# A change to a kernel

A Trainium2 kernel in raw Bass. Each change is traced through the code before it is run; then its result is given, and at the end why.

## The inputs

From the reference program:

~~~python
D_MODEL = 1024
BATCH = 1
SEQ = 512
DEPTH = 2
DEC_BATCH = 1
DEC_SEQ = 64
PAST_LEN = 512
CHUNK = 64
Q_BLOCK = 128
HEAD_DIM = 64
N_HEADS = (3 * D_MODEL // 4) // HEAD_DIM
MIX_WIDTH = N_HEADS * HEAD_DIM
MEM_WIDTH = D_MODEL // 4
N_MEM_HEADS = MEM_WIDTH // HEAD_DIM
N_MEM = 256
D_FF = -(-8 * D_MODEL // (3 * 256)) * 256
N_FOX = (DEPTH + 1) // 2
N_SB = DEPTH // 2
FOX_IN = 3 * MIX_WIDTH + N_HEADS + MEM_WIDTH
SB_IN = 3 * MIX_WIDTH + MEM_WIDTH
EPS = 1e-6
SCALE = HEAD_DIM ** -0.5
kernel_name = "fox_stickbreak_memory_streaming_step"
_drawn_inputs = setup_inputs
def setup_inputs(seed: int = 0) -> dict:
    key = jax.random.key(seed)
    ks = jax.random.split(key, 24)
    nrm = lambda k, shape, s=1.0: jax.random.normal(k, shape, jnp.float32) * s
    return {
        "x_prompt": nrm(ks[0], (BATCH, SEQ, D_MODEL)),
        "x_sample": nrm(ks[1], (DEC_BATCH, DEC_SEQ, D_MODEL)),
        "mem_prompt": nrm(ks[2], (BATCH, N_MEM, D_MODEL)),
        "cache_fox_k": nrm(ks[3], (N_FOX, DEC_BATCH, PAST_LEN, N_HEADS, HEAD_DIM)),
        "cache_fox_v": nrm(ks[4], (N_FOX, DEC_BATCH, PAST_LEN, N_HEADS, HEAD_DIM)),
        "cache_fox_logf": jax.nn.log_sigmoid(2.0 + nrm(ks[5], (N_FOX, DEC_BATCH, PAST_LEN, N_HEADS))),
        "cache_sb_k": nrm(ks[6], (N_SB, DEC_BATCH, PAST_LEN, N_HEADS, HEAD_DIM)),
        "cache_sb_v": nrm(ks[7], (N_SB, DEC_BATCH, PAST_LEN, N_HEADS, HEAD_DIM)),
        "cache_mem_k": nrm(ks[8], (DEPTH, DEC_BATCH, N_MEM, N_MEM_HEADS, HEAD_DIM)),
        "cache_mem_v": nrm(ks[9], (DEPTH, DEC_BATCH, N_MEM, N_MEM_HEADS, HEAD_DIM)),
        "g_mix": 1.0 + nrm(ks[10], (DEPTH, D_MODEL), 0.02),
        "w_in_fox": nrm(ks[11], (N_FOX, D_MODEL, FOX_IN), D_MODEL ** -0.5),
        "b_f": 2.0 + nrm(ks[12], (N_FOX, N_HEADS), 0.5),
        "w_in_sb": nrm(ks[13], (N_SB, D_MODEL, SB_IN), D_MODEL ** -0.5),
        "g_mem": 1.0 + nrm(ks[14], (DEPTH, D_MODEL), 0.02),
        "w_mem_kv": nrm(ks[15], (DEPTH, D_MODEL, 2 * MEM_WIDTH), D_MODEL ** -0.5),
        "w_out": nrm(ks[16], (DEPTH, MIX_WIDTH + MEM_WIDTH, D_MODEL), (MIX_WIDTH + MEM_WIDTH) ** -0.5),
        "g_ffn": 1.0 + nrm(ks[17], (DEPTH, D_MODEL), 0.02),
        "w_gate_up": nrm(ks[18], (DEPTH, D_MODEL, 2 * D_FF), D_MODEL ** -0.5),
        "w_down": nrm(ks[19], (DEPTH, D_FF, D_MODEL), D_FF ** -0.5),
        "g_final": 1.0 + nrm(ks[20], (D_MODEL,), 0.02),
    }
def setup_inputs(seed=0):
    import zlib
    import numpy as np
    out = dict(_drawn_inputs(seed))
    spreads = {}
    factors = {'g_mem': 2.76, 'g_ffn': 2.871, 'g_final': 8.632, 'cache_sb_k': 8.0, 'cache_sb_v': 3.172}
    for name, (base, spread) in spreads.items():
        noise = np.random.default_rng([zlib.crc32(name.encode()), seed]).standard_normal(out[name].shape)
        drawn = base * np.exp(spread * noise) if base else spread * noise
        out[name] = __import__('jax').numpy.asarray(drawn.astype(out[name].dtype))
    for name, factor in factors.items():
        out[name] = (out[name] * factor).astype(out[name].dtype)
    return out
~~~

## The kernel

This version passes the check below. Parts that the changes do not touch are left out, as marked.

~~~python
from contextlib import ExitStack
import concourse.bass as bass
import concourse.mybir as mybir
import numpy as np
from concourse.alu_op_type import AluOpType as ALU
F32 = mybir.dt.float32
F32R = mybir.dt.float32r
BF16 = mybir.dt.bfloat16
ACT = mybir.ActivationFunctionType
AX = mybir.AxisListType.X
P = 128
D_MODEL = 1024
SEQ = 512
DEC = 64
# ... lines 15 to 17 left out
HEADS = 12
# ... lines 19 to 24 left out
TOK = DEC + SEQ
HALF = TOK // 2
KT = D_MODEL // P
FT = D_FF // P
PAIRS = HEADS // 2
MEM_PAIRS = MEM_HEADS // 2
QT = SEQ // P
MB = N_MEM // P
KEYS_S = PAST + DEC
SLAB = KT * P
IN_TILES = 2 + 3 * PAIRS
OUT_TILES = KT
GU_TILES = 2 * FT
CHUNKS = (6, 8, 8)
CHUNK0 = (0, 6, 14)
OUT_PAIRS = KT // 2
PRODUCTS = 7
LAYER_UNITS = FT + len(CHUNKS) * OUT_PAIRS
LAYER_PRODUCTS = LAYER_UNITS * PRODUCTS
RING = 3
QCOLS = 4 * P
MKV_TILES = 4
MKV_SLABS = DEPTH * MKV_TILES
# ... lines 48 to 54 stand in the diff
SPARE = range(2, MKV_SLABS)
X_BESIDE = ((), (), (0, 1), (2,), (3,), (4,), (5,), (6, 7))
def at_least(eng, sem, value):
    if not (isinstance(value, int) and value <= 0):
        eng.wait_ge(sem, value)
def build(nc, x_t, mem_t, w_mkv, w_in, w_f, w_out, w_gu, w_dn, gains, b_f, ck, cv, clf, cmk, cmv,
# ... lines 61 to 67 left out
    gain = sb("gain", [P, 7 * KT])
# ... lines 69 to 77 left out
    eps = sb("eps", [P, 1])
# ... lines 79 to 82 left out
    at = lambda name, shape, dt=F32: sb(name, shape, dt, region)
# ... lines 84 to 100 left out
    o_hi = at("o_hi", [P, KT, TOK], F32R)
    o_lo = at("o_lo", [P, KT, TOK], F32R)
    w1_raw = at("w1_raw", [P, 2, SLAB])
    w1_hi = [at(f"w1_hi{i}", [P, SLAB], F32R) for i in range(2)]
    w1_lo = [at(f"w1_lo{i}", [P, SLAB], F32R) for i in range(2)]
# ... lines 106 to 134 left out
    f_new = sb("f_new", [P, 8, HALF])
# ... lines 136 to 145 left out
    psum = lambda name, shape: ctx.enter_context(nc.psum_tensor(name, shape, F32))
    acc = psum("acc", [P, 2, 2, 512])
    score = psum("score", [P, 2, 512])
    turned = psum("turned", [P, 512])
    out_ps = psum("out_ps", [P, 512])
    sem = lambda name: ctx.enter_context(nc.semaphore(name))
# ... lines 152 to 161 left out
    slab_done = sem("slab_done")
    acc_free = sem("acc_free")
# ... lines 164 to 175 left out
    cache_in = [sem(f"cache_in{i}") for i in range(2)]
    cum_in = [sem(f"cum_in{i}") for i in range(2)]
# ... lines 178 to 183 stand in the diff
    sq_added = sem("sq_added")
    rstd_made = sem("rstd_made")
# ... lines 186 to 200 left out
    gained = sem("gained")
    x7_summed = sem("x7_summed")
    x7_hi_made = sem("x7_hi_made")
    x7_lo_made = sem("x7_lo_made")
    kept = sem("kept")
    gate_summed = sem("gate_summed")
    gated = sem("gated")
    silu_made = sem("silu_made")
    gate_made = [sem(f"gate_made{i}") for i in range(2)]
    up_made = sem("up_made")
    prod_made = [sem(f"prod_made{i}") for i in range(2)]
    f_summed = sem("f_summed")
    tail_summed = sem("tail_summed")
    fhi_made = sem("fhi_made")
    flo_made = sem("flo_made")
# ... lines 216 to 219 left out
    sums_made = sem("sums_made")
    dhi_made = sem("dhi_made")
    plain_lo = sem("plain_lo")
    sum_lo = sem("sum_lo")
    d_done = sem("d_done")
    x_added = sem("x_added")
# ... lines 226 to 230 left out
    def raw(s, par, cols=SLAB):
# ... lines 232 to 240 left out
    def halves(tile):
        return tile.rearrange("p (h c) -> p h c", h=2)
# ... lines 243 to 253 left out
        def __init__(self, layer, half, par, mem=False, tiles=(), spread=(0,) * UNITS, fill=0, last=False, counts=None,
                     offset=0):
# ... lines 256 to 314 left out
        last = Call(layer, ATTNS // 2 - 1, 1, False, [(IN_TILES - 1, "v"), (IN_TILES, "o"), (IN_TILES + 1, "o")],
                    (2, 2, 1, 1, 3, 1, 1, 1, 0) + (1,) * 7, last=True, counts=(5, 7, 7), offset=3)
# ... lines 317 to 324 left out
    class Unit:
        def __init__(self, index):
# ... lines 327 to 339 left out
            self.k, self.odd = divmod(at, 2)
            self.pairs = count // 2
            self.tail = self.gate and at == count - 1
            self.tile = CHUNK0[self.chunk] + self.odd * self.pairs + self.k
            self.before_chunk = (self.index - at) * PRODUCTS
# ... lines 345 to 358 stand in the diff
    def gate_of(h):
        return ffn_b[:, 1 + h, :]
    def copied(u, s):
# ... lines 362 to 370 stand in the diff
        return summed(u, r)
    def f_base(layer, chunk):
        return sum(3 * n // 2 + 3 for n in CHUNKS) * layer + sum(3 * n // 2 + 3 for n in CHUNKS[:chunk])
    def f_count(u, k, block):
        base = f_base(u.layer, u.chunk) + 3 * k
        if block < 2:
            return base + 1
        if k == u.pairs - 1:
            return base + 2 + TAIL_BLOCKS.index(block)
        return base + (2 if block < 4 else 3)
    def f_done(u):
        return f_base(u.layer, u.chunk) + 3 * u.k
    def f_sums(u):
        return u.layer * sum(3 * n // 2 - 2 for n in CHUNKS) + sum(3 * n // 2 - 2 for n in CHUNKS[:u.chunk]) \
            + 3 * u.k + u.odd
    X7_LOWS = 2 * QT - 1 + len(TAIL_BLOCKS)
# ... lines 387 to 394 left out
        def slab(s, par, src, cols=SLAB):
# ... lines 396 to 436 left out
        for layer in range(DEPTH):
# ... lines 438 to 498 left out
        for i, cols in enumerate((slice(HALF, TOK), slice(0, HALF))):
# ... lines 500 to 507 left out
    def _(pool):
        def low(s, par, cols=SLAB):
# ... lines 510 to 542 left out
        for layer in range(DEPTH):
            s0 = layer_slab(layer)
# ... lines 545 to 552 left out
            def plain(u, r):
                n = u.index * PRODUCTS + r
                pool.wait_ge(dhi_made, n + 1)
                pool.tensor_tensor(d_lo[:, n % RING, 0:u.cols], weight(u, r),
                                   d_hi[:, n % RING, 0:u.cols].bitcast(F32), ALU.subtract).then_inc(plain_lo, 1)
# ... lines 558 to 586 stand in the diff
                    pool.wait_ge(wlo_made, s0 + IN_TILES + 3)
                else:
# ... lines 589 to 613 stand in the diff
    @block.tensor
    def _(pe):
        def passes(s, par, k, hi, lo, out, first, last):
# ... lines 617 to 619 left out
            for n, (w, a) in enumerate(parts):
                for h, (c0, c1) in enumerate(cuts):
                    mm = pe.matmul(out[h][:, 0:c1 - c0], w[:, k * P:(k + 1) * P], a[:, c0:c1],
# ... lines 623 to 626 left out
        def begin(s, t):
            pe.wait_ge(wlo_made, s + 1)
            at_least(pe, acc_free, t - 1)
        def product(s, t, par, out, hi, lo, before=None):
            begin(s, t)
            for k in range(KT):
                if before is not None:
                    before(k)
                mm = passes(s, par, k, hi[:, k, :], lo[:, k, :], out, k == 0, k == KT - 1)
            mm.then_inc(slab_done, 1)
# ... lines 637 to 702 left out
        def turn_blocks(n, tile, blocks, beside=None):
# ... lines 704 to 808 left out
        for layer in range(DEPTH):
            s0, t0 = layer_slab(layer), layer_tile(layer)
# ... lines 811 to 815 left out
            if layer == 0:
                pe.wait_ge(wf_lo_made, 1)
                pe.wait_ge(score_free, LAYER_USE[layer] + 2)
                for h in range(2):
                    for k in range(KT):
                        parts = ((wf_hi, xg_hi), (wf_hi, xg_lo), (wf_lo, xg_hi))
                        for n, (w, a) in enumerate(parts):
                            mm = pe.matmul(score[0:HEADS, h, 0:HALF], w[:, k * HEADS:(k + 1) * HEADS],
                                           a[:, k, h * HALF:(h + 1) * HALF],
                                           start=(k == 0 and n == 0), stop=(k == KT - 1 and n == 2))
                    mm.then_inc(score_ready, 1)
# ... lines 827 to 829 left out
            calls(pe, layer, attention)
            so, to = s0 + IN_TILES, t0 + IN_TILES
# ... lines 832 to 838 stand in the diff
                                 skip_group_check=True)
            def mean_half(u, h):
                use = attn_use(layer, ATTNS) + h
                if h == 0:
                    pe.wait_ge(sq_added, (KT - 1) * (2 * layer + 2))
                pe.wait_ge(score_free, use)
                pe.matmul(score[:, 1 - u.index % 2, 0:HALF], mean, sumsq[:, h * HALF:(h + 1) * HALF],
                          start=True, stop=True).then_inc(score_ready, 1)
            pe.wait_ge(score_free, attn_use(layer, ATTNS))
            for prev, u, nxt in layer_units(layer):
                before_prev = units[u.index - 2] if u.at > 1 else None
                for r in range(PRODUCTS):
                    n, bank, f = u.index * PRODUCTS + r, u.bank(r), F_OF[r]
# ... lines 852 to 858 stand in the diff
                        else:
                            pe.wait_ge(x_added, (before_prev.d + 1) * PRODUCTS)
                    elif r == 0 and prev is not None:
                        pe.wait_ge(score_free, attn_use(layer, ATTNS) + 2)
                    elif r == 1 and prev is None:
                        pe.wait_ge(acc_free, to + OUT_TILES)
# ... lines 865 to 881 stand in the diff
                    for k in range(u.kts):
                        if u.gate and prev is None:
                            pe.wait_ge(x7_lo_made, x7_count(layer, k, f))
                        if not u.gate and u.m == 0 and k in (0, u.kts - 1):
                            pe.wait_ge(flo_made, f_count(u, k if k else u.kts - 2, f))
                        hi, lo = (w[:, n % RING, k * P:(k + 1) * P] for w in (d_hi, d_lo))
                        a_hi, a_lo = (x7_hi, x7_lo) if u.gate else (f_hi, f_lo)
                        for i, (w, a) in enumerate(((hi, a_hi), (hi, a_lo), (lo, a_hi))):
# ... lines 890 to 897 stand in the diff
        mean_of(0, sumsq[:, :], True, False)
        mean_of(0, work_c[:, 0, :], False, False)
# ... lines 900 to 902 left out
    def _(act):
        def high(s, par, cols=SLAB):
# ... lines 905 to 910 left out
        def factor(use, width=TOK):
# ... lines 912 to 916 left out
        def split_x(norm, m, g):
            if norm:
                last = units[norm // 2 * LAYER_UNITS - OUT_PAIRS + m // 2].d
                act.wait_ge(x_added, last * PRODUCTS + 6 + m % 2)
            if g is not None:
                act.activation(xg_hi[:, m, :], x[:, m, :], ACT.Copy,
                               scale=gain[:, g * KT + m:g * KT + m + 1]).then_inc(xhi_made, 1)
            square(norm, m, m)
        def square(norm, t, m):
            if t > 2:
                act.wait_ge(sq_added, (KT - 1) * norm + t - 2)
            out = sumsq[:, :] if t == 0 else work_c[:, t % 2, :]
            act.activation(out, x[:, m, :], ACT.Square).then_inc(sq_made, 1)
# ... lines 930 to 1055 left out
        for layer in range(DEPTH):
            s0 = layer_slab(layer)
# ... lines 1058 to 1073 left out
            def d_high(u, r):
                n = u.index * PRODUCTS + r
# ... lines 1076 to 1082 stand in the diff
                else:
                    act.wait_ge(sums_made, sum_count(u, r))
                act.activation(d_hi[:, n % RING, 0:u.cols], weight(u, r), ACT.Copy).then_inc(dhi_made, 1)
# ... lines 1086 to 1119 stand in the diff
                if sums:
                    act.wait_ge(f_summed, f_sums(u) + sums)
                if u.k == 0 and not u.odd:
# ... lines 1123 to 1133 stand in the diff
                for m, h, added in blocks:
                    cols = slice(h * HALF, (h + 1) * HALF)
                    act.wait_ge(x_added, base + added)
                    act.wait_ge(sq_added, (KT - 1) * 2 * DEPTH + m - 2)
                    act.activation(work_c[:, m % 2, cols], x[:, m, cols], ACT.Square).then_inc(sq_made, 1)
            def rstd_half(h):
                out = rstd[:, h * HALF:(h + 1) * HALF]
                act.wait_ge(score_ready, attn_use(layer, ATTNS) + h + 1)
                act.activation(out, score[:, 1 - units[layer * LAYER_UNITS].index % 2, 0:HALF], ACT.Ln, bias=eps[:, :]) \
                    .then_inc(score_free, 1)
                act.drain()
# ... lines 1145 to 1213 stand in the diff
                    high(layer_slab(layer + 1) + t, t)
                if down and u.m == 0:
                    act.preload_act_table_set("natural_log_exp_and_others")
                if u.gate:
                    silu(u, 1)
            if layer < DEPTH - 1:
# ... lines 1220 to 1226 stand in the diff
            act.activation(out, (turned if h else score[:, 0, :])[:, 0:HALF], ACT.Ln, bias=eps[:, :])
            act.drain()
            act.activation(out, out, ACT.Exp, scale=-0.5).then_inc(rstd_made, 1)
    @block.vector
    def _(dve):
        def x_low(norm, m, g):
            dve.wait_ge(xhi_made, KT * (norm // 2) + m + 1)
            dve.scalar_tensor_tensor(out=xg_lo[:, m, :], in0=x[:, m, :],
                                     scalar=gain[:, g * KT + m:g * KT + m + 1],
                                     in1=xg_hi[:, m, :].bitcast(F32), op0=ALU.mult,
                                     op1=ALU.subtract).then_inc(xlo_made, 1)
# ... lines 1238 to 1284 left out
        def queries(slab, tpar, par, scale, stick=False):
# ... lines 1286 to 1387 left out
        for layer in range(DEPTH):
# ... lines 1389 to 1410 left out
            queries(s0 + 1, 1, 1, -SCALE).then_inc(qkv_ready, 1)
            dve.drain()
            dve.sem_inc(acc_free, 1)
            calls(dve, layer, attention)
# ... lines 1415 to 1442 stand in the diff
                                  ALU.subtract).then_inc(x7_lo_made, 1)
            def d_sum(u, s):
                a11, a21, a12, a22 = copy_room(u)
                if s == 0:
                    dve.wait_ge(a21_copied, u.index + 1)
                    dve.wait_ge(a22_in[u.index % 2], 16 * (u.index // 2 + 1))
                    dve.tensor_tensor(copied(u, 1), a21, a22, ALU.add).then_inc(sums_made, 1)
                elif s == 1:
                    dve.wait_ge(sums_made, u.index * 4 + 1)
                    dve.tensor_tensor(copied(u, 2), copied(u, 1), a11, ALU.subtract).then_inc(sums_made, 1)
                elif s == 2:
                    dve.tensor_tensor(copied(u, 3), a11, a21, ALU.subtract).then_inc(sums_made, 1)
                else:
                    dve.wait_ge(a12_in, 16 * (u.index + 1))
                    dve.wait_ge(sums_made, u.index * 4 + 3)
# ... lines 1458 to 1460 left out
            def d_low(u, r):
                n = u.index * PRODUCTS + r
                dve.wait_ge(dhi_made, n + 1)
                dve.tensor_tensor(d_lo[:, n % RING, 0:u.cols], weight(u, r),
                                  d_hi[:, n % RING, 0:u.cols].bitcast(F32), ALU.subtract).then_inc(sum_lo, 1)
# ... lines 1466 to 1493 stand in the diff
                dve.wait_ge(gate_made[h], u.g + 1)
                if h:
                    dve.wait_ge(up_made, u.g + 1)
                else:
# ... lines 1498 to 1586 stand in the diff
            for k in range(KT):
                dve.scalar_tensor_tensor(out=x[:, k, cols], in0=x[:, k, cols],
                                         scalar=gain[:, 6 * KT + k:6 * KT + k + 1], in1=rstd[:, cols],
# ... lines 1590 to 1592 left out
    rows, cols = w.shape
# ... lines 1594 to 1676 left out
~~~

## The check

Each version is built for the chip and then run in the instruction-level simulator with its race detector on. The run must end, and the outputs must be finite and agree with the reference within bounds. A version can fail by a data race, a semaphore race, a deadlock, NaN or inf, wrong values, a read of memory that it has not written, or a refusal by the build. The simulator fills memory that was never written with NaN and refuses most reads of bytes that still belong to an earlier tile.

## Change 1, to the kernel above

~~~diff
--- before.py
+++ after.py
@@ -48,7 +48,7 @@
 LAYER_TILES = IN_TILES + OUT_TILES
 LAYER_SLABS = IN_TILES + OUT_TILES
 OUT_ORDER = (0, 4, 1, 5, 2, 6, 3, 7)
-TAIL_BLOCKS = (2, 4, 5, 3, 6)
+TAIL_BLOCKS = (4, 2, 5, 3, 6)
 ATTNS = MEM_PAIRS + PAIRS
 UNITS = 2 * QT + 1
 C_ID, C_MEAN, C_FOX, C_FOXS, C_SBN, C_SBNS, C_END = 0, 128, 256, 384, 448, 576, 640
@@ -178,6 +178,7 @@
     kv_stored = sem("kv_stored")
     mem_stored = sem("mem_stored")
     x_new = sem("x_new")
+    out_half = sem("out_half")
     xhi_made = sem("xhi_made")
     xlo_made = sem("xlo_made")
     sq_made = sem("sq_made")
@@ -345,14 +346,14 @@
         def bank(self, r):
             if r % 2 == 0:
                 return score[:, self.index % 2, 0:HALF]
-            return turned[:, 0:HALF] if r == 1 else out_ps[:, 0:HALF]
+            return (turned if (r == 3) == (self.index % 2 == 0) else out_ps)[:, 0:HALF]
     units = [Unit(index) for index in range(DEPTH * LAYER_UNITS)]
     def layer_units(layer):
         mine = units[layer * LAYER_UNITS:(layer + 1) * LAYER_UNITS]
         return zip([None] + mine[:-1], mine, mine[1:] + [None])
-    PLAIN = (0, 1, 6)
-    F_OF = (0, 2, 4, 1, 5, 3, 6)
-    ADD_TO = ((0, 0), (0, 0), (0, 1), (1, 1), (1, 1), (0, 1), (1, 0))
+    PLAIN = (0, 3, 6)
+    F_OF = (0, 1, 4, 2, 5, 3, 6)
+    ADD_TO = ((0, 0), (1, 1), (0, 1), (0, 0), (1, 1), (0, 1), (1, 0))
     ffn_a, ffn_b = (t[:, :, :].rearrange("p a (h c) -> p (a h) c", h=2) for t in (work_a, work_b))
     def kept_of(n):
         return ffn_a[:, n, :] if n < 4 else ffn_b[:, 0, :]
@@ -362,9 +363,9 @@
         n = (u.index + s) % 4
         return acc[:, n // 2, n % 2, 0:u.cols]
     def summed(u, r):
-        return copied(u, {2: 2, 3: 1, 4: 3, 5: 0}[r])
+        return copied(u, {1: 1, 2: 2, 4: 3, 5: 0}[r])
     def sum_count(u, r):
-        return u.index * 4 + {2: 2, 3: 1, 4: 3, 5: 4}[r]
+        return u.index * 4 + {1: 1, 2: 2, 4: 3, 5: 4}[r]
     def weight(u, r):
         if r in PLAIN:
             return d_raw[:, (0, 2, 3 + u.index % 2)[PLAIN.index(r)], 0:u.cols]
@@ -558,29 +559,32 @@
             def f_low(u, own, src):
                 pool.tensor_tensor(f_lo[:, own, u.k, :], src, f_hi[:, own, u.k, :].bitcast(F32), ALU.subtract) \
                     .then_inc(flo_made, 1)
-            def f_blocks(u):
+            def f_sum(u):
                 pool.wait_ge(prod_made[0], u.g + 1)
                 pool.wait_ge(prod_made[1], u.g + 1)
-                made = f_base(u.layer, u.chunk) + 3 * u.k
-                sums = f_sums(u)
-                if not u.odd:
+                if u.odd:
+                    pool.tensor_tensor(f_new[:, 5:7, :], f_new[:, 4:5, :].to_broadcast([P, 2, HALF]),
+                                       f_new[:, 1:3, :], ALU.subtract).then_inc(f_summed, 1)
+                else:
                     pool.tensor_tensor(f_new[:, 1, :], f_new[:, 2, :], f_new[:, 0, :], ALU.subtract) \
                         .then_inc(f_summed, 1)
-                    pool.wait_ge(fhi_made, made + 1)
+            def f_last_sum(u):
+                pool.wait_ge(f_summed, f_sums(u) + 1)
+                pool.tensor_tensor(f_new[:, 7, :], f_new[:, 3, :], f_new[:, 5, :], ALU.subtract).then_inc(f_summed, 1)
+            def f_first_low(u):
+                made = f_base(u.layer, u.chunk) + 3 * u.k
+                pool.wait_ge(fhi_made, made + u.odd + 1)
+                if u.odd:
+                    f_low(u, slice(2, 4), f_new[:, 3:5, :])
+                else:
                     f_low(u, slice(0, 2), f_new[:, 0:2, :])
-                    return
-                pool.tensor_tensor(f_new[:, 5:7, :], f_new[:, 4:5, :].to_broadcast([P, 2, HALF]), f_new[:, 1:3, :],
-                                   ALU.subtract).then_inc(f_summed, 1)
-                pool.wait_ge(f_summed, sums + 1)
-                pool.tensor_tensor(f_new[:, 7, :], f_new[:, 3, :], f_new[:, 5, :], ALU.subtract).then_inc(f_summed, 1)
-                pool.wait_ge(fhi_made, made + 2)
-                f_low(u, slice(2, 4), f_new[:, 3:5, :])
-                pool.wait_ge(fhi_made, made + 3)
+            def f_last_low(u):
+                pool.wait_ge(fhi_made, f_base(u.layer, u.chunk) + 3 * u.k + 3)
                 f_low(u, slice(4, 7), f_new[:, 5:8, :])
-            def f_tail(u):
+            def f_tail(u, blocks):
                 made = f_base(u.layer, u.chunk) + 3 * u.k + 2
-                for n, own in enumerate(TAIL_BLOCKS):
-                    pool.wait_ge(fhi_made, made + n)
+                for own in blocks:
+                    pool.wait_ge(fhi_made, made + TAIL_BLOCKS.index(own))
                     f_low(u, own, f_new[:, own + 1, :])
             for t in range(OUT_TILES):
                 if t == 2:
@@ -589,25 +593,33 @@
                     low(s0 + IN_TILES + t, t % 2)
                 if t:
                     add_square(2 * layer + 1, t - 1)
-            for r in (0, 1):
-                plain(units[layer * LAYER_UNITS], r)
+            plain(units[layer * LAYER_UNITS], 0)
             add_square(2 * layer + 1, KT - 1)
             for prev, u, nxt in layer_units(layer):
                 last = u.chunk == len(CHUNKS) - 1 and not u.gate
+                gated_before = prev is not None and prev.gate and not prev.tail
                 if prev is not None and prev.tail:
-                    f_tail(prev)
-                elif prev is not None and prev.gate:
-                    f_blocks(prev)
+                    f_tail(prev, (4, 2))
+                elif gated_before:
+                    f_sum(prev)
+                plain(u, 3)
+                if prev is not None and prev.tail:
+                    f_tail(prev, (5, 3, 6))
+                elif gated_before:
+                    if prev.odd:
+                        f_last_sum(prev)
+                    f_first_low(prev)
                 if last and u.m:
                     for n in range(2 * u.m - 2, 2 * u.m):
                         add_square(2 * layer + 2, n)
                 plain(u, 6)
+                if nxt is not None:
+                    plain(nxt, 0)
+                if gated_before and prev.odd:
+                    f_last_low(prev)
                 if last and layer < DEPTH - 1 and u.m >= OUT_PAIRS - 2:
                     t = u.m - OUT_PAIRS + 2
                     low(layer_slab(layer + 1) + t, t)
-                if nxt is not None:
-                    plain(nxt, 0)
-                    plain(nxt, 1)
             if layer < DEPTH - 1:
                 for n in range(KT - 2, KT):
                     add_square(2 * layer + 2, n)
@@ -832,7 +844,13 @@
             for t in range(2, OUT_TILES - 1):
                 product(so + t, to + t, t % 2, banks(t % 2), o_hi, o_lo)
             pe.wait_ge(turned_free, 2 * DEPTH + (layer + 1) * LAYER_ROUNDS)
-            product(so + OUT_TILES - 1, to + OUT_TILES - 1, 1, (turned, out_ps), o_hi, o_lo)
+            begin(so + OUT_TILES - 1, to + OUT_TILES - 1)
+            for h, bank in ((1, out_ps), (0, turned)):
+                for k in range(KT):
+                    for n, (w, a) in enumerate(((w1_hi, o_hi), (w1_hi, o_lo), (w1_lo, o_hi))):
+                        mm = pe.matmul(bank[:, 0:HALF], w[1][:, k * P:(k + 1) * P], a[:, k, h * HALF:(h + 1) * HALF],
+                                       start=(k == 0 and n == 0), stop=(k == KT - 1 and n == 2))
+                mm.then_inc(out_half if h else slab_done, 1)
             def mean_of(h, squares, first, last):
                 bank = turned if h else score[:, 0, :]
                 return pe.matmul(bank[:, 0:HALF], mean, squares[:, h * HALF:(h + 1) * HALF], start=first, stop=last,
@@ -852,7 +870,7 @@
                     if r in PLAIN:
                         pe.wait_ge(plain_lo, u.index * 3 + PLAIN.index(r) + 1)
                     else:
-                        pe.wait_ge(sum_lo, u.index * 4 + r - 1)
+                        pe.wait_ge(sum_lo, u.index * 4 + (r if r < 3 else r - 1))
                     if r == 0 and before_prev is not None:
                         if before_prev.gate:
                             pe.wait_ge(prod_made[0], before_prev.g + 1)
@@ -865,17 +883,17 @@
                     elif r == 1 and prev.gate:
                         pe.wait_ge(gate_made[0], prev.g + 1)
                     elif r == 1:
-                        pe.wait_ge(x_added, prev.d * PRODUCTS + 2)
+                        pe.wait_ge(x_added, prev.d * PRODUCTS + 4)
                     elif r == 3 and prev is not None and prev.gate:
                         pe.wait_ge(prod_made[1], prev.g + 1)
                     elif r == 3 and prev is not None:
                         pe.wait_ge(x_added, prev.d * PRODUCTS + 6)
                     if r in (2, 4, 5, 6) and not u.gate:
-                        pe.wait_ge(x_added, u.d * PRODUCTS + r - 1)
+                        pe.wait_ge(x_added, u.d * PRODUCTS + {2: 1, 4: 3, 5: 2, 6: 5}[r])
                     elif r == 6:
                         pe.wait_ge(up_made, u.g + 1)
                     elif r in (2, 4, 5):
-                        pe.wait_ge(kept, u.g * 3 + {2: 1, 4: 2, 5: 3}[r])
+                        pe.wait_ge(kept, u.g * 3 + {2: 1, 4: 3, 5: 2}[r])
                     if r == 6 and u.index == DEPTH * LAYER_UNITS - 1:
                         pe.wait_ge(sq_added, (KT - 1) * 2 * DEPTH + KT - 3)
                         mean_of(1, sumsq[:, :], True, False)
@@ -890,8 +908,8 @@
                             mm = pe.matmul(bank, w, a[:, f, k, :], start=(k == 0 and i == 0 and r in (0, 1, 3)),
                                            stop=(k == u.kts - 1 and i == 2), skip_group_check=True)
                     mm.then_inc(d_done, 1)
-                    if prev is None and r in (2, 4):
-                        mean_half(u, r // 4)
+                    if prev is None and r in (2, 3):
+                        mean_half(u, r - 2)
         pe.wait_ge(sq_made, KT * 2 * DEPTH + KT + 1)
         mean_of(1, work_c[:, 0, :], False, False)
         mean_of(1, work_c[:, 1, :], False, True).then_inc(score_ready, 1)
@@ -1076,7 +1094,7 @@
                 at_least(act, d_done, n - RING + 1)
                 if r == 0:
                     act.wait_ge(a1_in, 16 * (u.index + 1))
-                elif r == 1:
+                elif r == 3:
                     act.wait_ge(a12_in, 16 * (u.index + 1))
                 elif r == 6:
                     act.wait_ge(a22_in[u.index % 2], 16 * (u.index // 2 + 1))
@@ -1086,34 +1104,42 @@
             def copy_a21(u):
                 act.wait_ge(a1_in, 16 * (u.index + 1))
                 if u.at:
-                    act.wait_ge(sum_lo, (u.index - 1) * 4 + 2)
+                    act.wait_ge(sum_lo, (u.index - 1) * 4 + 1)
                 else:
-                    act.wait_ge(x_new, KT * layer + KT - 1)
+                    act.wait_ge(x_new, (KT + 1) * layer + KT - 1)
                 act.activation(copied(u, 0), d_raw[:, 1, 0:u.cols], ACT.Copy).then_inc(a21_copied, 1)
             def gain_x(t):
                 m, odd = OUT_ORDER[t], t % 2
-                act.wait_ge(x_new, KT * layer + t + 1)
+                act.wait_ge(x_new, (KT + 1) * layer + t + 1)
                 at_least(act, x7_lo_made, layer * X7_LOWS + t - odd)
                 out = f_new[:, 3:5, :] if odd else f_new[:, 0:3:2, :]
                 g = (4 + layer) * KT + m
                 act.activation(out, halves(x[:, m, :]), ACT.Copy, scale=gain[:, g:g + 1]).then_inc(gained, 1)
+            def gain_half(h):
+                m = OUT_ORDER[KT - 1]
+                act.wait_ge(x_new, (KT + 1) * layer + KT + 1 - h)
+                if h:
+                    act.wait_ge(x7_lo_made, layer * X7_LOWS + KT - 2)
+                g = (4 + layer) * KT + m
+                act.activation(f_new[:, 3 + h, :], x[:, m, h * HALF:(h + 1) * HALF], ACT.Copy,
+                               scale=gain[:, g:g + 1]).then_inc(gained, 1)
             def x7_high(t):
                 k, odd = divmod(t, 2)
                 own, src = (slice(2, 7), f_new[:, 3:8, :]) if odd else (slice(0, 2), f_new[:, 0:2, :])
-                act.wait_ge(x7_summed, layer * (KT + 1) + t + 1)
+                act.wait_ge(x7_summed, layer * (KT + 2) + t + 1)
                 act.activation(x7_hi[:, own, k, :], src, ACT.Copy).then_inc(x7_hi_made, 1)
             def x7_tail(own):
-                if own < 4:
-                    act.wait_ge(gained, KT * (layer + 1))
+                if own in (2, 3):
+                    act.wait_ge(gained, (KT + 1) * layer + KT + (own == 2))
                 else:
-                    act.wait_ge(x7_summed, layer * (KT + 1) + KT + own // 6)
+                    act.wait_ge(x7_summed, layer * (KT + 2) + KT + {4: 0, 5: 1, 6: 2}[own])
                 act.activation(x7_hi[:, own, QT - 1, :], f_new[:, own + 1, :], ACT.Copy).then_inc(x7_hi_made, 1)
             def keep(u, n):
-                act.wait_ge(d_done, u.index * PRODUCTS + (1, 3, 4)[n])
-                act.activation(kept_of(n), u.bank((0, 2, 3)[n]), ACT.Copy).then_inc(kept, 1)
+                act.wait_ge(d_done, u.index * PRODUCTS + n + 1)
+                act.activation(kept_of(n), u.bank(n), ACT.Copy).then_inc(kept, 1)
             def silu(u, h):
                 act.wait_ge(gated, u.g * 2 + h + 1)
-                act.activation(u.bank(5 if h else 1), gate_of(h), ACT.Silu).then_inc(silu_made, 1)
+                act.activation(u.bank(5 if h else 3), gate_of(h), ACT.Silu).then_inc(silu_made, 1)
             def f_high(u, own, src, sums):
                 act.wait_ge(prod_made[0], u.g + 1)
                 act.wait_ge(prod_made[1], u.g + 1)
@@ -1123,11 +1149,12 @@
                     at_least(act, d_done, u.before_chunk)
                 act.activation(f_hi[:, own, u.k, :], src, ACT.Copy).then_inc(fhi_made, 1)
             def f_tail(u, own):
-                act.wait_ge(prod_made[0], u.g + 1)
-                if own > 2:
+                if own == 2:
+                    act.wait_ge(prod_made[0], u.g + 1)
+                elif own == 3:
                     act.wait_ge(prod_made[1], u.g + 1)
-                if own > 3:
-                    act.wait_ge(tail_summed, u.layer * 2 * len(CHUNKS) + u.chunk * 2 + (2 if own == 6 else 1))
+                else:
+                    act.wait_ge(tail_summed, (u.layer * len(CHUNKS) + u.chunk) * 3 + own - 3)
                 act.activation(f_hi[:, own, u.k, :], f_new[:, own + 1, :], ACT.Copy).then_inc(fhi_made, 1)
             def last_squares(blocks):
                 base = units[-1].d * PRODUCTS
@@ -1145,69 +1172,67 @@
                 act.activation(out, out, ACT.Exp, scale=-0.5).then_inc(rstd_made, 1)
             act.wait_ge(kv_stored, 32 * PAIRS * (layer + 1))
             first = units[layer * LAYER_UNITS]
-            for t in range(OUT_TILES):
+            for t in range(OUT_TILES - 1):
                 if t < OUT_TILES - 2:
                     high(s0 + IN_TILES + t + 2, t % 2)
                 gain_x(t)
-                if t < OUT_TILES - 1:
-                    square(2 * layer + 1, t, OUT_ORDER[t])
-                    x7_high(t)
-                if t == OUT_TILES - 2:
-                    copy_a21(first)
-                    d_high(first, 0)
-                    d_high(first, 1)
-                    d_high(first, 2)
+                square(2 * layer + 1, t, OUT_ORDER[t])
+                x7_high(t)
+            copy_a21(first)
+            d_high(first, 0)
+            d_high(first, 1)
+            gain_half(1)
+            x7_tail(4)
+            d_high(first, 2)
+            gain_half(0)
             x7_tail(2)
-            x7_tail(4)
             square(2 * layer + 1, KT - 1, OUT_ORDER[KT - 1])
             for own in (5, 3, 6):
                 x7_tail(own)
             for prev, u, nxt in layer_units(layer):
                 down = u.chunk == len(CHUNKS) - 1 and not u.gate
+                tail = prev is not None and prev.tail
+                gated_before = prev is not None and prev.gate and not prev.tail
                 if prev is not None:
                     d_high(u, 2)
-                if prev is not None and prev.tail:
+                if tail:
+                    f_tail(prev, 4)
                     f_tail(prev, 2)
-                    f_tail(prev, 4)
                 if u.gate:
                     keep(u, 0)
                 d_high(u, 3)
-                if prev is not None and prev.tail:
+                if tail:
                     f_tail(prev, 5)
-                elif prev is not None and prev.gate:
-                    if prev.odd:
-                        f_high(prev, slice(2, 4), f_new[:, 3:5, :], 0)
-                    else:
-                        f_high(prev, slice(0, 2), f_new[:, 0:2, :], 1)
+                elif gated_before and prev.odd:
+                    f_high(prev, slice(2, 4), f_new[:, 3:5, :], 0)
+                elif gated_before:
+                    f_high(prev, slice(0, 2), f_new[:, 0:2, :], 1)
+                if u.gate:
+                    keep(u, 1)
+                d_high(u, 4)
+                if tail:
+                    f_tail(prev, 3)
+                    f_tail(prev, 6)
+                if nxt is not None:
+                    copy_a21(nxt)
+                if down and u.m:
+                    split_x(2 * layer + 2, 2 * u.m - 2, 1 if layer == 0 else None)
+                if u.gate:
+                    keep(u, 2)
+                d_high(u, 5)
                 if prev is None:
                     rstd_half(0)
-                d_high(u, 4)
-                if prev is not None and prev.tail:
-                    f_tail(prev, 3)
-                    f_tail(prev, 6)
-                elif prev is not None and prev.gate and prev.odd:
+                if gated_before and prev.odd:
                     f_high(prev, slice(4, 7), f_new[:, 5:8, :], 2)
-                if u.gate and prev is not None:
-                    silu(u, 0)
-                if u.gate:
-                    keep(u, 1)
-                d_high(u, 5)
-                if nxt is not None:
-                    copy_a21(nxt)
-                if u.gate:
-                    keep(u, 2)
+                if down and u.m:
+                    split_x(2 * layer + 2, 2 * u.m - 1, 1 if layer == 0 else None)
+                d_high(u, 6)
                 if prev is None:
                     rstd_half(1)
-                d_high(u, 6)
-                if prev is None:
+                if u.gate:
                     silu(u, 0)
-                if down and u.m:
-                    split_x(2 * layer + 2, 2 * u.m - 2, 1 if layer == 0 else None)
                 if nxt is not None:
                     d_high(nxt, 0)
-                if down and u.m:
-                    split_x(2 * layer + 2, 2 * u.m - 1, 1 if layer == 0 else None)
-                if nxt is not None:
                     d_high(nxt, 1)
                 if down and layer < DEPTH - 1 and u.m >= OUT_PAIRS - 2:
                     t = u.m - OUT_PAIRS + 2
@@ -1220,7 +1245,7 @@
                 for m in range(KT - 2, KT):
                     split_x(2 * layer + 2, m, 1)
             else:
-                last_squares(((KT - 2, 0, 2), (KT - 1, 1, 5), (KT - 2, 1, 6), (KT - 1, 0, 7)))
+                last_squares(((KT - 2, 0, 4), (KT - 1, 1, 5), (KT - 2, 1, 6), (KT - 1, 0, 7)))
         for i, h in enumerate((1, 0)):
             out = rstd[:, h * HALF:(h + 1) * HALF]
             act.wait_ge(score_ready, LAYER_USE[DEPTH] + i + 1)
@@ -1415,28 +1440,39 @@
             def residual(t):
                 m = OUT_ORDER[t]
                 dve.wait_ge(slab_done, s0 + IN_TILES + t + 1)
-                if t < OUT_TILES - 1:
-                    dve.tensor_tensor(halves(x[:, m, :]), acc[:, t % 2, :, 0:HALF], halves(x[:, m, :]),
-                                      ALU.add).then_inc(x_new, 1)
-                else:
-                    for bank, cols in ((turned, slice(0, HALF)), (out_ps, slice(HALF, TOK))):
-                        last = dve.tensor_tensor(x[:, m, cols], bank[:, 0:HALF], x[:, m, cols], ALU.add)
-                    last.then_inc(x_new, 1)
+                dve.tensor_tensor(halves(x[:, m, :]), acc[:, t % 2, :, 0:HALF], halves(x[:, m, :]),
+                                  ALU.add).then_inc(x_new, 1)
                 dve.drain()
                 dve.sem_inc(acc_free, 1)
+            def residual_half(h):
+                out = x[:, OUT_ORDER[KT - 1], h * HALF:(h + 1) * HALF]
+                if h:
+                    dve.wait_ge(out_half, layer + 1)
+                else:
+                    dve.wait_ge(slab_done, s0 + IN_TILES + OUT_TILES)
+                dve.tensor_tensor(out, (out_ps if h else turned)[:, 0:HALF], out, ALU.add).then_inc(x_new, 1)
             def x7_sum(t):
-                dve.wait_ge(gained, KT * layer + t + 1)
+                dve.wait_ge(gained, (KT + 1) * layer + t + 1)
                 if t % 2 == 0:
                     dve.tensor_tensor(f_new[:, 1, :], f_new[:, 2, :], f_new[:, 0, :], ALU.subtract) \
                         .then_inc(x7_summed, 1)
                     return
-                second = dve.tensor_tensor(f_new[:, 5:7, :], f_new[:, 4:5, :].to_broadcast([P, 2, HALF]),
-                                           f_new[:, 1:3, :], ALU.subtract)
-                if t == OUT_TILES - 1:
-                    second.then_inc(x7_summed, 1)
-                    return
+                dve.tensor_tensor(f_new[:, 5:7, :], f_new[:, 4:5, :].to_broadcast([P, 2, HALF]),
+                                  f_new[:, 1:3, :], ALU.subtract)
                 dve.drain()
                 dve.tensor_tensor(f_new[:, 7, :], f_new[:, 3, :], f_new[:, 5, :], ALU.subtract).then_inc(x7_summed, 1)
+            def x7_tail_sum(own):
+                one, two = {4: (4, 1), 5: (4, 2), 6: (3, 5)}[own]
+                if own == 4:
+                    dve.wait_ge(gained, (KT + 1) * layer + KT)
+                elif own == 6:
+                    dve.wait_ge(gained, (KT + 1) * layer + KT + 1)
+                    dve.wait_ge(x7_summed, layer * (KT + 2) + KT)
+                dve.tensor_tensor(f_new[:, own + 1, :], f_new[:, one, :], f_new[:, two, :], ALU.subtract) \
+                    .then_inc(x7_summed, 1)
+            def x7_tail_low(own):
+                dve.wait_ge(x7_hi_made, layer * X7_LOWS + KT + TAIL_BLOCKS.index(own))
+                x7_low(KT - 1, own, f_new[:, own + 1, :])
             def x7_low(t, own, src):
                 k = t // 2
                 dve.tensor_tensor(x7_lo[:, own, k, :], src, x7_hi[:, own, k, :].bitcast(F32),
@@ -1466,28 +1502,28 @@
             def d_add(u, r):
                 a, h = ADD_TO[r]
                 out = x[:, 2 * u.m + a, h * HALF:(h + 1) * HALF]
-                if r in (1, 4, 5):
-                    dve.wait_ge(x_added, u.d * PRODUCTS + {1: 1, 4: 4, 5: 3}[r])
+                if r in (3, 4, 5):
+                    dve.wait_ge(x_added, u.d * PRODUCTS + r - 2)
                 dve.wait_ge(d_done, u.index * PRODUCTS + r + 1)
                 dve.tensor_tensor(out, u.bank(r), out, ALU.add).then_inc(x_added, 1)
             def gate(u, h):
-                bank = u.bank(5 if h else 1)
-                dve.wait_ge(kept, u.g * 3 + (2 if h else 1))
-                dve.wait_ge(d_done, u.index * PRODUCTS + (6 if h else 2))
-                dve.tensor_tensor(bank, bank, kept_of(1 if h else 0), ALU.add).then_inc(gate_summed, 1)
+                bank = u.bank(5 if h else 3)
+                dve.wait_ge(kept, u.g * 3 + (3 if h else 1))
+                dve.wait_ge(d_done, u.index * PRODUCTS + (6 if h else 4))
+                dve.tensor_tensor(bank, bank, kept_of(2 if h else 0), ALU.add).then_inc(gate_summed, 1)
                 if u.at == 0:
                     dve.wait_ge(rstd_made, 3 * layer + 3 + h)
                 dve.wait_ge(gate_summed, u.g * 2 + h + 1)
                 dve.tensor_tensor(gate_of(h), bank, rstd[:, h * HALF:(h + 1) * HALF], ALU.mult).then_inc(gated, 1)
             def scale_gate(u, h):
-                bank = u.bank(5 if h else 1)
+                bank = u.bank(5 if h else 3)
                 dve.wait_ge(silu_made, u.g * 2 + h + 1)
                 dve.tensor_tensor(bank if h else kept_of(4), bank, rstd[:, h * HALF:(h + 1) * HALF],
                                   ALU.mult).then_inc(gate_made[h], 1)
             def up(u):
-                dve.wait_ge(kept, u.g * 3 + 3)
+                dve.wait_ge(kept, u.g * 3 + 2)
                 dve.wait_ge(d_done, u.index * PRODUCTS + 5)
-                dve.tensor_tensor(kept_of(3), u.bank(4), kept_of(2), ALU.add).then_inc(up_made, 1)
+                dve.tensor_tensor(kept_of(3), u.bank(4), kept_of(1), ALU.add).then_inc(up_made, 1)
             def prod(u, h):
                 slot = (3, 4)[h] if u.odd else (0, 2)[h]
                 at_least(dve, flo_made, f_done(u))
@@ -1498,89 +1534,96 @@
                     dve.wait_ge(d_done, u.index * PRODUCTS + 7)
                 bank, own = (u.bank(5), kept_of(3)) if h else (u.bank(6), kept_of(4))
                 dve.tensor_tensor(f_new[:, slot, :], bank, own, ALU.mult).then_inc(prod_made[h], 1)
-            def tail_sums(u):
-                dve.wait_ge(prod_made[1], u.g + 1)
-                dve.wait_ge(flo_made, f_count(u, u.k, 0))
-                dve.tensor_tensor(f_new[:, 5:7, :], f_new[:, 4:5, :].to_broadcast([P, 2, HALF]), f_new[:, 1:3, :],
-                                  ALU.subtract).then_inc(tail_summed, 1)
-                dve.wait_ge(prod_made[0], u.g + 1)
-                dve.wait_ge(tail_summed, u.layer * 2 * len(CHUNKS) + u.chunk * 2 + 1)
-                dve.tensor_tensor(f_new[:, 7, :], f_new[:, 3, :], f_new[:, 5, :], ALU.subtract).then_inc(tail_summed, 1)
+            def tail_sum(u, own):
+                one, two = {4: (4, 1), 5: (4, 2), 6: (3, 5)}[own]
+                made = (u.layer * len(CHUNKS) + u.chunk) * 3
+                if own == 4:
+                    dve.wait_ge(prod_made[1], u.g + 1)
+                    dve.wait_ge(flo_made, f_count(u, u.k, 0))
+                elif own == 6:
+                    dve.wait_ge(prod_made[0], u.g + 1)
+                    dve.wait_ge(tail_summed, made + 1)
+                dve.tensor_tensor(f_new[:, own + 1, :], f_new[:, one, :], f_new[:, two, :], ALU.subtract) \
+                    .then_inc(tail_summed, 1)
             dve.wait_ge(kv_stored, 32 * PAIRS * (layer + 1))
             first = units[layer * LAYER_UNITS]
-            for t in range(OUT_TILES):
+            for t in range(OUT_TILES - 1):
                 residual(t)
                 if t == 0:
                     low(s0 + IN_TILES + 2)
                 x7_sum(t)
-                if t < OUT_TILES - 1:
-                    own, src = (slice(2, 7), f_new[:, 3:8, :]) if t % 2 else (slice(0, 2), f_new[:, 0:2, :])
-                    dve.wait_ge(x7_hi_made, layer * X7_LOWS + t + 1)
-                    x7_low(t, own, src)
-                if t == OUT_TILES - 2:
-                    for s in range(3):
-                        d_sum(first, s)
-                    d_low(first, 2)
-            for n, own in enumerate(TAIL_BLOCKS):
-                dve.wait_ge(x7_hi_made, layer * X7_LOWS + KT + n)
-                x7_low(KT - 1, own, f_new[:, own + 1, :])
-                if n == 1:
-                    dve.wait_ge(x7_summed, layer * (KT + 1) + KT)
-                    dve.tensor_tensor(f_new[:, 7, :], f_new[:, 3, :], f_new[:, 5, :], ALU.subtract) \
-                        .then_inc(x7_summed, 1)
+                own, src = (slice(2, 7), f_new[:, 3:8, :]) if t % 2 else (slice(0, 2), f_new[:, 0:2, :])
+                dve.wait_ge(x7_hi_made, layer * X7_LOWS + t + 1)
+                x7_low(t, own, src)
+            for n in range(3):
+                d_sum(first, n)
+            d_low(first, 1)
+            residual_half(1)
+            x7_tail_sum(4)
+            x7_tail_low(4)
+            d_low(first, 2)
+            residual_half(0)
+            dve.drain()
+            dve.sem_inc(acc_free, 1)
+            x7_tail_low(2)
+            x7_tail_sum(5)
+            x7_tail_sum(6)
             for prev, u, nxt in layer_units(layer):
                 down = u.chunk == len(CHUNKS) - 1 and not u.gate and layer < DEPTH - 1
                 if prev is not None:
-                    if not prev.gate:
+                    if prev.gate:
+                        prod(prev, 0)
+                    else:
                         d_add(prev, 6)
-                    elif not prev.tail:
-                        prod(prev, 0)
                     d_low(u, 2)
+                    if prev.tail:
+                        tail_sum(prev, 5)
+                        tail_sum(prev, 6)
+                else:
+                    x7_tail_low(5)
+                    x7_tail_low(3)
                 if not u.gate:
                     d_add(u, 0)
                 d_sum(u, 3)
-                d_low(u, 3)
-                if u.gate and prev is not None:
-                    gate(u, 0)
-                elif not u.gate:
+                if prev is None:
+                    x7_tail_low(6)
+                if not u.gate:
                     d_add(u, 1)
                 d_low(u, 4)
-                if u.gate and prev is not None:
-                    scale_gate(u, 0)
-                elif not u.gate:
+                if nxt is not None:
+                    d_sum(nxt, 0)
+                if not u.gate:
                     d_add(u, 2)
                 d_low(u, 5)
-                if u.gate and prev is None:
+                if nxt is not None:
+                    d_sum(nxt, 1)
+                if u.gate:
                     gate(u, 0)
-                if not u.gate:
+                else:
                     d_add(u, 3)
                 if nxt is not None:
-                    d_sum(nxt, 0)
-                    d_sum(nxt, 1)
+                    d_sum(nxt, 2)
                 if u.gate:
                     up(u)
+                    scale_gate(u, 0)
                 else:
                     d_add(u, 4)
                 if down and u.m:
-                    x_low(2 * layer + 2, 2 * u.m - 2, 1)
-                    x_low(2 * layer + 2, 2 * u.m - 1, 1)
+                    x_low(2 * layer + 2, u.m - 1, 1)
+                if u.gate:
+                    gate(u, 1)
+                else:
+                    d_add(u, 5)
                 if nxt is not None:
-                    d_sum(nxt, 2)
-                if not u.gate:
-                    d_add(u, 5)
-                    continue
-                if prev is None:
-                    scale_gate(u, 0)
-                gate(u, 1)
-                scale_gate(u, 1)
+                    d_low(nxt, 1)
+                if u.gate:
+                    scale_gate(u, 1)
+                    prod(u, 1)
                 if u.tail:
-                    prod(u, 0)
-                prod(u, 1)
-                if u.tail:
-                    tail_sums(u)
+                    tail_sum(u, 4)
             d_add(units[(layer + 1) * LAYER_UNITS - 1], 6)
             if layer < DEPTH - 1:
-                for n in range(KT - 2, KT):
+                for n in range(OUT_PAIRS - 1, KT):
                     x_low(2 * layer + 2, n, 1)
         for i, cols in enumerate((slice(HALF, TOK), slice(0, HALF))):
             dve.wait_ge(rstd_made, 3 * DEPTH + 2 + i)
~~~

### Trace

1. Hunks in diff order.
 - `TAIL_BLOCKS` becomes (4,2,5,3,6).
 - Semaphore `out_half` is new.
 - `bank` alternates `turned`/`out_ps` by unit parity. `PLAIN`, `F_OF`, `ADD_TO`, `summed` and `sum_count` swap products 1 and 3.
 - Pool: `f_blocks` is split into `f_sum`, `f_last_sum`, `f_first_low` and `f_last_low`; `f_tail` takes blocks; `plain(nxt, 0)` moves.
 - PE: the last out tile runs per half, h=1 in `out_ps` first. Waits on `sum_lo`, `x_added` and `kept` change, and `mean_half` moves to r=2,3.
 - ACT: `d_high`, `copy_a21`, `gain_half`, `x7_tail`, `keep`, `silu`, `f_tail`, loop order, `last_squares`.
 - DVE: `residual_half`, `x7_tail_sum`, `x7_tail_low`, `d_add`, `gate`, `up`, `tail_sum`, loop order.

2. Counts on the operand side. DVE calls `d_low` for r = 1,2,4,5, and PE waits `u.index * 4 + (r if r < 3 else r - 1)`, giving 1,2,3,4. Pool does plain 0,3,6, giving 1,2,3. ACT issues `d_high` as 0,1 (one unit early), then 2..6, so `dhi_made` n+1 matches. With r=3 plain, `weight` gives `d_raw` slot 2 and ACT waits `a12_in`. These agree.

3. Does reusing the four `copied` banks overwrite a live sum? `copied(nxt,0)` is `copied(u,1)`, read by r=1. `copy_a21(nxt)` waits `sum_lo` (index-1)*4+1, which is `d_low(u,1)`. `d_sum(nxt,0)` writes the bank of `copied(u,2)` after `d_low(u,4)`. `d_sum(nxt,1)` writes that of `copied(u,3)` (r=4) after `d_low(u,5)`. `d_sum(nxt,2)` writes that of `copied(u,0)` (r=5), also after `d_low(u,5)`. Each `d_low` waited on its `d_high`, so no write meets a reader. The write lines of `d_sum` s=3 are left out.

4. Do ACT and DVE meet in one `copied` bank? `d_high(u,1)` waits only `sums_made` 4i+1, then reads `copied(u,1)`. `d_sum(u,1)` also waits 4i+1 and reads `copied(u,1)`. Nothing orders these two reads when `u` is a layer's first unit or follows a down unit. For the first unit they can start together. Formerly `copied(u,1)` was read at r=3, behind `d_high(u,2)`, which waited for 4i+2. Both accesses are reads of settled bytes, so the values are safe. The Trainium skill's PSUM page warns that ScalarE and VectorE reads of one bank × quadrant at once also raise a collision. The printed check does not state that a pair of reads is counted; this remains the open risk.

5. Arithmetic of the swap. `bank(0,2,4,6)` is one score bank, and 1 and 5 share the other odd bank: for an even index r=1 and r=5 give `out_ps` and r=3 gives `turned`. Starts at 0,1,3 are right. `keep` n copies banks 0,1,2. gate 0 = bank 3 + kept 0, up = bank 4 + kept 1, gate 1 = bank 5 + kept 2. These are the old formulas relabelled. PE waits `kept` 1 before r=2, 2 before r=5 and 3 before r=4, so every copy precedes its accumulation.

6. Bank handoff to the next unit. `bank(1)` of nxt is `bank(3)` of u, and PE waits `gate_made[0]`. `bank(3)` of nxt is `bank(5)` of u, and PE waits `prod_made[1]`. For down units, `d_add(3)` is the 4th and PE waits `prev.d * 7 + 4`; `d_add(5)` is the 6th and PE waits 6. Within a down unit, r=2 waits 1, r=5 waits 2, r=4 waits 3 and r=6 waits 5; all fit DVE order. `d_add` 3,4,5 wait 1,2,3, matching `ADD_TO` pairs (0,3), (1,4), (2,5).

7. Reuse of `kept_of`. `keep(nxt,0)` follows `silu(u,0)`, which waited `gated`. `keep(nxt,1)` follows `d_done` past r=6, which waited `up_made`. `keep(nxt,2)` follows `silu(u,1)`. `kept_of(4)` is read by `prod(prev,0)` before `scale_gate(u,0)` on DVE. Closed.

8. Last out tile. PE writes h=1 to `out_ps` and increments `out_half` to layer+1, then writes h=0 to `turned` and increments `slab_done`. `w[1]` picks the second list entry, right for t=7. DVE reads `out_ps` while PE writes `turned`, a different bank. `acc_free` comes after `residual_half(0)` and a drain. Unit 0 has even parity in both layers (22+12=34 units), so r=1 uses `out_ps` behind `acc_free`, and r=3 uses `turned` later.

9. Norm counts per layer. `x_new` is 7+2=9=KT+1, `gained` 9, `x7_summed` 7+3=10=KT+2, `x7_lo_made` 7+5=12=`X7_LOWS`. `gain_half(1)` waits `x_new` 8 and 6 lows, so slots 3..7 are free. `x7_tail_sum(4)` waits `gained` 8; ACT block 4 waits `x7_summed` 8, block 5 waits 9, block 6 waits 10. ACT and DVE both follow 4,2,5,3,6. `x7_count`'s body is left out.

10. The first unit, checked for a cycle. PE finishes r=2 and `mean_half(0)`, then r=3, then waits in `mean_half(1)` for `rstd_half(0)`. ACT reaches that after `d_high(5)`, which needs `d_done` 3 and `sums_made` 4. DVE posts the latter in `d_sum(u,3)`, after tail lows 5 and 3 that ACT fed before its loop. `d_high(6)` needs `d_done` 4, already met. `rstd_half(1)` then precedes `silu(u,0)`; `gate(u,0)` needs only `rstd_made` from half 0. No cycle.

11. A middle gate unit. `d_high(nxt,1)` needs `d_done` 7i+6, so r=5 done; r=5 does not need it. `gate(u,1)` precedes DVE's wait for `dhi_made` of (nxt,1), and ACT posts that before `silu(u,1)`. `prod(u,1)` may wait for the previous pair's `f_last_low`; Pool reaches it after `plain(nxt,0)`, which ACT feeds before `silu(u,1)`. No cycle.

12. Tails. `tail_summed` is 3 per chunk: ACT waits +1, +2, +3 for blocks 4,5,6. DVE makes 4 in the tail unit and 5,6 in the next, after `prod(prev,0)`. `f_new` 5 = 4-1, 6 = 4-2 and 7 = 3-5 equal the old sums. Pool waits `made + TAIL_BLOCKS.index(own)`, matching ACT order. Nontail `f_sums` stays 1+2 per pair.

13. Squares. In down unit m, Pool adds 2m-2 and 2m-1 after plain 3; ACT makes them around `d_high(5)`, before `d_high(6)`, as Pool needs. `x_low` handles 0,1,2 in the loop and 3..7 after it: eight in order. The last squares wait 4,5,6,7, the final additions of blocks (0,0), (1,1), (0,1), (1,0).

14. Weighing: every count and handoff that the printed lines show agrees, and no cycle appears. The riskiest access is ACT's early read of `copied(u,1)` beside `d_sum(u,1)`: its data is closed by the `sums_made` 4i+1 wait, while the bank overlap of two reads is not. If the check counts that, the failure is a bank conflict (B). The forecast is a pass with that reservation.

Verdict before the run: it passes the check (chance of passing: 66 in 100).

### Result

The version failed with a data race.

~~~text
PsumBankConflict: PSUM bank conflict (core 0): Activation READ(acc) and the earlier DVE READ(acc) both use PSUM bank 1, partitions 0-31, and nothing orders them: the earlier instruction is DVE instruction #435 and engine Activation is only synchronized with DVE instructions through #434.
Prior Instruction I-17863 : DVE TensorTensor wait:S[sums_made]>=1 out=[dt.float32@acc_set+1024:[[2048, 128], [1, 512]]] in=[dt.float32@acc_set+512:[[2048, 128], [1, 512]], dt.float32@d_raw_set:[[2560, 128], [1, 512]]] op=AluOpType.subtract  update:S[sums_made]++1
Current Instruction I-13643 : ACT Activation wait:S[sums_made]>=1 out=[dt.float32r@d_hi_set+512:[[1536, 128], [1, 512]]] in=[dt.float32@acc_set+512:[[2048, 128], [1, 512]], 0, 1, 0] func=ActivationFunctionType.Copy  update:S[dhi_made]++1
~~~

## Trying a fix

Step 4 names it: `d_high(first, 1)`'s ACT read overlaps DVE #435, `d_sum(first, 1)`; ACT is synchronized through #434, as `sums_made` 1 promises. The swap's `1: 1` set it off; it must be 2. Separately, odd unit 67's `bank(5)` is now `turned`, which early `mean_of(1)` overwrites.

~~~diff
--- before.py
+++ after.py
@@ -366,5 +366,5 @@
         return copied(u, {1: 1, 2: 2, 4: 3, 5: 0}[r])
     def sum_count(u, r):
-        return u.index * 4 + {1: 1, 2: 2, 4: 3, 5: 4}[r]
+        return u.index * 4 + {1: 2, 2: 2, 4: 3, 5: 4}[r]
     def weight(u, r):
         if r in PLAIN:
@@ -896,4 +896,5 @@
                         pe.wait_ge(kept, u.g * 3 + {2: 1, 4: 3, 5: 2}[r])
                     if r == 6 and u.index == DEPTH * LAYER_UNITS - 1:
+                        pe.wait_ge(x_added, u.d * PRODUCTS + 6)
                         pe.wait_ge(sq_added, (KT - 1) * 2 * DEPTH + KT - 3)
                         mean_of(1, sumsq[:, :], True, False)
~~~

The higher `sums_made` count puts ACT after both sums that touch `copied(u, 1)`; DVE posts it before `d_low(u, 1)`, so no cycle forms. The `x_added` wait puts `mean_of(1)` after `d_add(u, 5)`, whose product PE has already issued. Neither patch changes a total. The risk is another handoff resting on left-out lines, such as DMA reuse of `d_raw` or the body of `x7_count`. Chance of passing: 82 in 100.

The patched version failed with a data race.

~~~text
RaceCondition: Single-core race (core 0)
WRITE(acc) without proper synchronization with prior op READ(acc) which is DVE instruction #448, but this WRITE is only synchronized with DVE instructions through #445.
Prior Instruction I-17892 : DVE TensorTensor wait:S[sums_made]>=3 out=[dt.float32@acc_set:[[2048, 128], [1, 512]]] in=[dt.float32@d_raw_set+1024:[[2560, 128], [1, 512]], dt.float32@acc_set+1024:[[2048, 128], [1, 512]]] op=AluOpType.subtract  update:S[sums_made]++1
Current Instruction I-17899 : DVE TensorTensor wait:S[a22_in1]>=16 out=[dt.float32@acc_set+1024:[[2048, 128], [1, 512]]] in=[dt.float32@acc_set+512:[[2048, 128], [1, 512]], dt.float32@d_raw_set+2048:[[2560, 128], [1, 512]]] op=AluOpType.add  update:S[sums_made]++1
~~~

### A second try, on top of the first

The bank conflict is gone and the wait before `mean_of(1)` stays; a DVE race that the conflict hid now shows. The prior instruction, DVE #448, is `d_sum(u, 3)` of unit 0, reading `copied(u, 2)` at acc+1024. The current write is `d_sum(nxt, 0)` into those bytes, synchronized through #445 only. Formerly it followed `d_low(u, 5)`, whose `dhi_made` wait implied `sums_made` 4; moved to just after `d_low(u, 4)`, it lost that. It must wait for the preceding unit's fourth sum. The same slip: `d_sum(nxt, 2)` overwrites `copied(u, 0)`, which `d_low(u, 5)` reads. In a down unit only waits that cover nothing newer than older DVE work stand between; `d_sum(nxt, 1)` follows that `d_low`, so waiting for its increment closes it. Waits in `d_sum` keep the new order.

~~~diff
--- before.py
+++ after.py
@@ -1482,4 +1482,5 @@
                 a11, a21, a12, a22 = copy_room(u)
                 if s == 0:
+                    at_least(dve, sums_made, u.index * 4)
                     dve.wait_ge(a21_copied, u.index + 1)
                     dve.wait_ge(a22_in[u.index % 2], 16 * (u.index // 2 + 1))
@@ -1489,4 +1490,5 @@
                     dve.tensor_tensor(copied(u, 2), copied(u, 1), a11, ALU.subtract).then_inc(sums_made, 1)
                 elif s == 2:
+                    dve.wait_ge(sums_made, u.index * 4 + 2)
                     dve.tensor_tensor(copied(u, 3), a11, a21, ALU.subtract).then_inc(sums_made, 1)
                 else:
~~~

Both waits are met by DVE instructions already issued, so they add no cycle, and no increment changes. The first puts `d_sum(nxt, 0)` after the fourth sum of the preceding unit; its increment lets `d_sum(nxt, 1)` follow `d_low(u, 4)`, and the second wait does the same for `d_low(u, 5)`. Left: same-engine hazards elsewhere in the reordered Pool, ACT and DVE loops, or in left-out DMA lines. Chance of passing: 77 in 100.

The patched version passed the check.

The run confirms that the patched program passes the check; it was not run on a chip. The patch cures both reported faults. It gives up the overlap of ACT's `copied(u, 1)` read with `d_sum(u, 1)`, and of `mean_of(1)` with `d_add(u, 5)`. Neither the `mean_of(1)` wait nor the one before `d_sum(nxt, 2)` was tested alone. The first try placed its remaining risk in left-out lines, but the write and the moved call of the next fault were in printed ones.

## Why change 1 failed

The rule that decides the first fault is in the Trainium skill's PSUM page and in the message: two engines may not access one bank and quadrant at once, reads included. The page measured ScalarE and VectorE reads colliding, with an error status and mostly wrong data. A chip would be harmed whenever the two reads overlap (this kernel was not run on one).

Before the change, this sum belonged to product 3. `d_high(u, 3)` followed `d_high(u, 2)` on ACT, whose wait for `u.index * 4 + 2` already covered `s == 1`.

The second fault falls under another rule, which its message shows: the check does not take issue order on DVE as proof that an earlier read of some bytes is over when a later DVE instruction writes them. A wait or an explicit drain must cover the reader. The run shows this as a fault of the check's ordering rule; it does not show whether a chip would be harmed by it.

The trace in hindsight. Step 4 found the exact pair and wrote "Nothing orders these two reads", then dismissed it: "Both accesses are reads of settled bytes, so the values are safe". The PSUM page cited in that same step says that colliding readers mostly get wrong data. Step 4 was right that the printed check does not say whether reads count, but the page that it cited counts them. Step 14 then carried this as a reservation and forecast a pass. Comparing the two `sums_made` thresholds with that page decided the case.

Step 3 missed the second fault. It concluded "no write meets a reader" from the `d_low` readers alone. `d_sum(u, 3)` also reads `copied(u, 2)`, and no wait left before `d_sum(nxt, 0)` covers it. For `copied(u, 0)`, "after `d_low(u,5)`" is issue order only in a down unit; in a gate unit the `gate_summed` wait in `gate(u, 0)` covers that reader.

Steps 5 and 13 also passed over a place. The last unit has index 67, so the new `bank` puts r=5 in `turned`, which `mean_of(1, sumsq[:, :], True, False)` also writes. The `x_added` wait at r=6 stopped at the fifth addition, while `d_add(u, 5)` is the sixth, and the printed `sq_added` wait does not cover that one. The patched version waits for it; no run reported this hazard.

To carry over. When a change moves a PSUM access to an earlier place, check that it is ordered with every access by another engine to that bank and quadrant, because on trn2 even a ScalarE read and a VectorE read of one bank and quadrant collide. For a moved write, check also that a wait or an explicit drain covers the last reads of its bytes by the same engine, because issue order alone does not satisfy the check. Two reads of one PSUM bank and quadrant by one engine need no such wait.
